# A change to a kernel

A Trainium2 kernel in raw Bass. Each change is traced through the code before it is run; then its result is given, and at the end why.

## The inputs

From the reference program:

~~~python
D_MODEL = 2048
BATCH = 1
SEQ = 256
DEPTH = 1
DEC_BATCH = 8
DEC_SEQ = 1
PAST_LEN = 256
PAGE_SIZE = 128
MIX_WIDTH = D_MODEL
ATT_WIDTH = MIX_WIDTH // 2
CONV_WIDTH = MIX_WIDTH - ATT_WIDTH
V_DIM = 128
N_ATT_HEADS = ATT_WIDTH // V_DIM
QK_HALF = V_DIM // 2
QK_DIM = 2 * QK_HALF
CONV_K = 3
N_GROUPS = 4
EXPERTS_PER_GROUP = 8
N_EXPERTS = N_GROUPS * EXPERTS_PER_GROUP
TOP_K = 2
D_EXPERT = D_MODEL // 4
MOE_BLOCK = 128
Q_BLOCK = 128
EPS = 1e-6
IN_COLS = 3 * ATT_WIDTH + 3 * CONV_WIDTH
kernel_name = "hybrid_diffattn_shortconv_hiermoe_step"
_drawn_inputs = setup_inputs
def setup_inputs(seed: int = 0) -> dict:
    key = jax.random.key(seed)
    ks = jax.random.split(key, 26)
    f32 = jnp.float32
    def nrm(k, shape, scale):
        return jax.random.normal(k, shape, f32) * scale
    n_pages = PAST_LEN // PAGE_SIZE
    n_used = DEC_BATCH * n_pages
    n_pool = n_used + max(1, n_used // 4)
    page_table = jax.random.permutation(ks[5], n_pool)[:n_used].reshape(DEC_BATCH, n_pages).astype(jnp.int32)
    return {
        "x_prompt": nrm(ks[0], (BATCH, SEQ, D_MODEL), 1.0),
        "x_sample": nrm(ks[1], (DEC_BATCH, DEC_SEQ, D_MODEL), 1.0),
        "cache_k": nrm(ks[2], (DEPTH, n_pool, PAGE_SIZE, N_ATT_HEADS, QK_DIM), 1.0),
        "cache_v": nrm(ks[3], (DEPTH, n_pool, PAGE_SIZE, N_ATT_HEADS, V_DIM), 1.0),
        "state_conv": nrm(ks[4], (DEPTH, DEC_BATCH, CONV_K - 1, CONV_WIDTH), 1.0),
        "page_table": page_table,
        "norm_mix": 1.0 + nrm(ks[6], (DEPTH, D_MODEL), 0.02),
        "w_in": nrm(ks[7], (DEPTH, D_MODEL, IN_COLS), D_MODEL ** -0.5),
        "g_q": 1.0 + nrm(ks[8], (DEPTH, QK_HALF), 0.02),
        "g_k": 1.0 + nrm(ks[9], (DEPTH, QK_HALF), 0.02),
        "lam_q1": nrm(ks[10], (DEPTH, QK_HALF), 0.1),
        "lam_k1": nrm(ks[11], (DEPTH, QK_HALF), 0.1),
        "lam_q2": nrm(ks[12], (DEPTH, QK_HALF), 0.1),
        "lam_k2": nrm(ks[13], (DEPTH, QK_HALF), 0.1),
        "g_sub": 1.0 + nrm(ks[14], (DEPTH, V_DIM), 0.02),
        "conv_w": nrm(ks[15], (DEPTH, CONV_K, CONV_WIDTH), CONV_K ** -0.5),
        "w_out": nrm(ks[16], (DEPTH, MIX_WIDTH, D_MODEL), MIX_WIDTH ** -0.5),
        "norm_ffn": 1.0 + nrm(ks[17], (DEPTH, D_MODEL), 0.02),
        "w_router_group": nrm(ks[18], (DEPTH, D_MODEL, N_GROUPS), D_MODEL ** -0.5),
        "b_router_group": nrm(ks[19], (DEPTH, N_GROUPS), 0.01),
        "w_router_expert": nrm(ks[20], (DEPTH, D_MODEL, N_EXPERTS), D_MODEL ** -0.5),
        "b_router_expert": nrm(ks[21], (DEPTH, N_EXPERTS), 0.01),
        "w_gate": nrm(ks[22], (DEPTH, N_EXPERTS, D_MODEL, D_EXPERT), D_MODEL ** -0.5),
        "w_up": nrm(ks[23], (DEPTH, N_EXPERTS, D_MODEL, D_EXPERT), D_MODEL ** -0.5),
        "w_down": nrm(ks[24], (DEPTH, N_EXPERTS, D_EXPERT, D_MODEL), D_EXPERT ** -0.5),
    }
def setup_inputs(seed=0):
    import zlib
    import numpy as np
    out = dict(_drawn_inputs(seed))
    spreads = {}
    factors = {'g_q': 3.228,
     'lam_q1': 5.193,
     'g_sub': 8.403,
     'b_router_group': 4.504,
     'b_router_expert': 26.83,
     'norm_ffn': 4.018}
    for name, (base, spread) in spreads.items():
        noise = np.random.default_rng([zlib.crc32(name.encode()), seed]).standard_normal(out[name].shape)
        drawn = base * np.exp(spread * noise) if base else spread * noise
        out[name] = __import__('jax').numpy.asarray(drawn.astype(out[name].dtype))
    for name, factor in factors.items():
        out[name] = (out[name] * factor).astype(out[name].dtype)
    return out
~~~

## The kernel

This version passes the check below. Parts that the changes do not touch are left out, as marked.

~~~python
from contextlib import ExitStack
import concourse.bass as bass
from concourse import mybir
F32 = mybir.dt.float32
I32 = mybir.dt.int32
ALU = mybir.AluOpType
ACT = mybir.ActivationFunctionType
AX = mybir.AxisListType
P = 128
D = 2048
KT = D // P
SEQ = 256
NB = 8
T = SEQ + NB
TT = 3
H = 8
HD = 128
HALF = HD // 2
ATT = H * HD
CONV = D - ATT
CT = CONV // P
PAST = 256
PAGE = 128
NPG = PAST // PAGE
GROUPS = 4
EPG = 8
NE = GROUPS * EPG
F = D // 4
FC = F // P
EPS = 1e-6
LAM_INIT = 0.8 - 0.6
FAR = -1e30
SLOTS = 8
UNIT = 4096
UC = UNIT // KT
TPU = UC // P
EG = 4
C = P // EG
NG = NE // EG
PASS_SLOTS = NE * C
MAXPASS = -(-T // C)
UPE = 6
UPG = UPE * EG
RG = 8
RE = RG + NE
FRONT = ([("q", u) for u in range(4)] + [("k", u) for u in range(4)] + [("v", u) for u in range(4)]
# ... lines 47 to 51 left out
NFRONT = len(FRONT)
COLUMN = {"q": 0, "k": ATT, "v": 2 * ATT, "B": 3 * ATT, "C": 3 * ATT + CONV, "X": 3 * ATT + 2 * CONV}
TILES = ([("q", h) for h in range(H)] + [("k", h) for h in range(H)] + [("v", h) for h in range(H)]
         + [(c, i) for i in range(CT) for c in "CXB"] + [("W", j) for j in range(KT)])
TILE_AT = {t: n for n, t in enumerate(TILES)}
BCX = 3 * H
PAGES_AT = [3, 3, 3, 3, 2, 2, 0, 0]
PAGES_BY = [sum(PAGES_AT[:i]) for i in range(CT + 1)]
NPAGES = NB * NPG
NIN = BCX + 3 * CT
HEAD0 = 2 * H + 2
SAMPLE0 = HEAD0 + 3 * H
PPU = 4
CONSTS = [("ident", P), ("ones", P), ("eps", 1), ("slope", 1), ("neg_c1", 1), ("c0", 1), ("kth", MAXPASS),
# ... lines 66 to 70 left out
NCONST = _n
NFIRST = CONST_AT["fold"][0]
LATE = [("iota", P), ("tri", P), ("group", NE), ("pad", 512 - 2 * P - NE)]
# ... lines 74 to 77 left out
SLOPES = [2.0 ** (-8.0 * (h + 1) / H) for h in range(H)]
STEPS = []
for _j in range(1, EG):
    STEPS += [(0, 0, _j - 1), (0, 1, _j - 1), (1, 0, _j - 1), (1, 1, _j - 1), (2, None, _j - 1)]
STEPS += [(0, 0, EG - 1), (0, 1, EG - 1), (1, 0, EG - 1), (2, None, EG - 1), (1, 1, EG - 1)]
NSTEPS = len(STEPS)
STEP_AT = {s: n for n, s in enumerate(STEPS)}
ADDS_BY, _n = {}, 0
for _s in STEPS:
    _n += 1 if _s[0] == 2 else 2
    ADDS_BY[_s] = _n
NADDS = _n
MIX_BANKS = {s: (6, 7) for s in STEPS}
MIX_BANKS.update({(0, 0, EG - 1): (0, 1), (1, 0, EG - 1): (2, 5), (2, None, EG - 1): (4,), (1, 1, EG - 1): (3, 6)})
Y_ORDER = ([(0, g) for g in range(4)] + [(1, g) for g in range(2)] + [None]
           + [(1, g) for g in range(2, 4)] + [(2, g) for g in range(4)])
Y_BANKS = (4, 1, 2, 0)
NY = 12
X0_BANKS = (3, 4, 5, 6)
X1_BANKS = (1, 2, 3, 4)
class Steps:
    def __init__(self, eng, sem):
        self.eng, self.sem, self.n, self.base = eng, sem, 0, 0
    def add(self, ins):
        ins.then_inc(self.sem, 1)
        self.n += 1
    def wait(self):
        self.eng.wait_ge(self.sem, self.base + self.n)
    def do(self, ins):
        self.add(ins)
        self.wait()
def build(nc, ins, outs):
    ctx = ExitStack()
    with ctx:
        def sb(name, shape, dt=F32):
            return ctx.enter_context(nc.sbuf_tensor(name, shape, dt))
        def sem(name):
            return ctx.enter_context(nc.semaphore(name))
# ... lines 116 to 124 left out
        xT_dram = nc.dram_tensor("xT_scratch", [P, KT, T], F32).ap()
        qrows_dram = nc.dram_tensor("qrows_scratch", [NB, ATT], F32).ap()
        bank = [ctx.enter_context(nc.psum_tensor(f"bank{i}", [P, 512], F32)) for i in range(8)]
        def const(name):
            a, b = CONST_AT[name]
            return consts[:, a:b]
        late0 = CONST_AT["dist"][0]
        def late(name):
            a, b = LATE_AT[name]
            return consts[:, late0 + a:late0 + b]
        ident = const("ident")
# ... lines 136 to 160 left out
        def piece(n):
            o[0] += n
            return small[:, o[0] - n:o[0]]
# ... lines 164 to 178 left out
        rms = piece(4)
# ... lines 180 to 192 left out
        sqy = [bc[:, y0 + T * i:y0 + T * i + T] for i in range(2)]
        sacc = bc[:, y0 + 2 * T:y0 + 3 * T]
# ... lines 195 to 202 left out
        logA = bc[64:64 + RE, y0 + 3500:y0 + 3500 + T]
# ... lines 204 to 214 left out
        def rt(n):
            o[0] += n
            return scratch[:, o[0] - n:o[0]].rearrange("p (t e) -> p t e", t=TT)
        def flat(n):
            o[0] += n
            return scratch[:, o[0] - n:o[0]]
# ... lines 221 to 228 left out
        both = both4[:, 0:TT * NE].rearrange("p (t e) -> p t e", t=TT)
# ... lines 230 to 292 left out
        o_rooted = sem("o_rooted")
# ... lines 294 to 305 left out
        y_squared = sem("y_squared")
        sq_added = sem("sq_added")
        y_T = sem("y_T")
        sums2 = sem("sums2")
        rms_ready = sem("rms_ready")
        h2_ready = sem("h2_ready")
# ... lines 312 to 350 left out
        def slot_of(n):
            return n % SLOTS
# ... lines 353 to 357 left out
        def arrived(eng, unit):
            s, value = front_at[unit]
            eng.wait_ge(slot_full[s], value)
        def used_wait(eng, n):
            kind, u = FRONT[n]
            if kind == "KP":
                eng.wait_ge(page_sum, PPU * (u + 1))
            elif kind == "QB":
                eng.wait_ge(page_mul, 8 * (u + 1))
            elif kind == "VP":
                eng.wait_ge(s_pv, u + 1)
            else:
                eng.wait_ge(tile_done, TILE_AT[(kind, TPU * u + TPU - 1)] + 1)
# ... lines 371 to 417 left out
            def stream_unit(g, j, i, s):
                half = i % 2
                src = (wg, wu, wd)[i // 2][bass.ds(g, 1), :, j, half * UNIT:(half + 1) * UNIT].rearrange("o p n -> p (o n)")
                sp.dma_start(ring[:, s, :], src).then_inc(slot_full[s], 16)
            def expert_used(m, it):
                j, i = divmod(m, UPE)
                if i in (0, 2):
                    sp.wait_ge(unit_used, it * (2 * EG) + (2 * j + i // 2 + 1))
                else:
                    sp.wait_ge({1: g_done, 3: u_done, 4: down_half, 5: down_done}[i], it * EG + (j + 1))
            def group(g, it):
                for j in range(EG):
                    for i in range(UPE):
                        m = j * UPE + i
                        s = slot_of(NFRONT + m)
                        expert_used(m - SLOTS, it)
                        stream_unit(g, j, i, s)
# ... lines 435 to 455 left out
            def added(step, n):
                sp.wait_ge(mix_added, every + (ADDS_BY[step] + n))
# ... lines 458 to 474 left out
        def _(pe):
# ... lines 476 to 505 left out
            def bank_free(n):
                if n < 3:
                    pe.wait_ge(xT_copied, 3 + n)
                    return
                kind, i = TILES[n - 3]
                s, value = {"q": (qk_ready, i + 1), "k": (qk_ready, H + i + 1), "v": (v_copied, i + 1),
                            "C": (c_copied, i + 1), "X": (u_ready, i + 1), "B": (conv_ready, i + 1),
                            "W": (y_copied, i + 1)}[kind]
                pe.wait_ge(s, value)
            def tile(n):
                kind, i = TILES[n]
                unit = (kind, i // TPU)
                if n == 0:
                    pe.wait_ge(w0_half, 16)
                else:
                    arrived(pe, unit)
                bank_free(n)
                w = ring[:, front_at[unit][0], :].rearrange("p (k c) -> p k c", k=KT)
                order = range(KT)
                src = hT
                if kind == "W":
                    order = [*range(H, KT), *range(H)]
                    src = cat
                for n_k, k in enumerate(order):
                    if n == 0:
                        pe.wait_ge(h_ready, k + 1)
                    if n == 0 and k == KT // 2:
                        arrived(pe, unit)
                    if kind == "W" and n_k == 0 and i == 0:
                        pe.wait_ge(conv_ready, CT)
                    if kind == "W" and n_k == H and i == 0:
                        pe.wait_ge(o_ready, H + 1)
                    m = pe.matmul(bank[n % 3][:, 0:T], w[:, k, (i % TPU) * P:(i % TPU + 1) * P], src[:, k, :],
                                  start=n_k == 0, stop=n_k == KT - 1)
                m.then_inc(tile_done, 1)
            def half_sums(t):
                pe.wait_ge(squared, t + 1)
                if t == 0:
                    pe.wait_ge(consts2_in, 16)
                if t >= 1:
                    pe.wait_ge(rooted, t)
                pe.matmul(bank[3][:, 0:T], const("blk"), sq[t % 2], start=True, stop=True).then_inc(summed, 1)
            def rows(t):
                src = qkT[:, t, :] if t < 2 * H else vT[t % 2]
                if t < 2 * H:
                    pe.wait_ge(qk_ready, t + 1)
                else:
                    pe.wait_ge(v_copied, t - 2 * H + 1)
                if t >= 1:
                    pe.wait_ge(rows_out, t)
                if t >= H:
                    for i in range(2):
                        pe.transpose(bank[4][:, i * P:i * P + P], src[:, i * P:i * P + P], ident)
                pe.transpose(bank[4][0:NB, 2 * P:3 * P], src[:, SEQ:T], ident).then_inc(rows_T, 1)
            def head_sums(h):
                pe.wait_ge(o_squared, h + 1)
                if h >= 1:
                    pe.wait_ge(o_rooted, h)
                pe.matmul(bank[3][:, 0:SEQ], const("ones"), osq, start=True, stop=True).then_inc(o_summed, 1)
            def head_scores(h):
                pe.wait_ge(qk_ready, H + h + 1)
                if h >= 1:
                    pe.wait_ge(biased, h)
                for q0, q1, b0 in ((P, SEQ, 0), (0, P, SEQ)):
                    for c in range(2):
                        half = slice(c * HALF, (c + 1) * HALF)
                        m = pe.matmul(bank[5 + c][:, b0:b0 + q1], qkT[half, h, q0:q1], qkT[half, H + h, 0:q1],
                                      start=True, stop=True)
                m.then_inc(scores, 1)
            def head_turn(h):
                pe.wait_ge(diffed, h + 1)
                if h >= 1:
                    pe.wait_ge(o_ready, h)
                pe.transpose(bank[7][:, 0:P], diff[:, 2 * P:3 * P], ident)
                pe.transpose(bank[7][:, P:2 * P], diff[:, 0:P], ident)
                pe.transpose(bank[7][:, 2 * P:3 * P], diff[:, P:2 * P], ident).then_inc(diff_T, 1)
            def head_pv(h):
                pe.wait_ge(diffT_copied, h + 1)
                pe.wait_ge(v_rows, h + 1)
                pe.matmul(bank[7][:, 0:SEQ], vrow[:, 0, h * HD:(h + 1) * HD], diffT[:, 0:SEQ], start=True, stop=False)
                pe.matmul(bank[7][:, P:SEQ], vrow[:, 1, h * HD:(h + 1) * HD], diffT[:, SEQ:SEQ + P],
                          start=False, stop=True).then_inc(pv, 1)
            def sample_rows():
                pe.wait_ge(page_sum, NPAGES)
                pe.wait_ge(biased, H)
                for g in range(NPG):
                    pe.transpose(bank[5][:, g * PAGE:(g + 1) * PAGE],
                                 keysc[:, g, :, :, :].rearrange("p c h b -> p (c h b)"), ident)
                pe.wait_ge(self_ready, 1)
                pe.matmul(bank[6][:, 0:1], selfqk, const("ones")[:, 0:1], start=True, stop=True).then_inc(s_T, 1)
            def sample_keys():
                pe.wait_ge(s_probs, 1)
                for g in range(NPG):
                    pe.matmul(bank[6][:, g * H * NB:(g + 1) * H * NB], rowsc[:, g * PAGE:(g + 1) * PAGE], const("sel"),
                              start=True, stop=True)
                pe.matmul(bank[6][:, 2 * H * NB:3 * H * NB], const("ones"), selfsel, start=True, stop=True).then_inc(s_pair, 1)
            def sample_pv():
                pe.wait_ge(s_pair_copied, 2)
# ... lines 604 to 616 left out
            def sample_pick():
                pe.wait_ge(s_pv_copied, 2)
                pe.wait_ge(o_rooted, H)
                pick = ident.rearrange("p (j r h) -> p h r j", j=4, h=H)
                for h in range(H):
                    m = pe.matmul(bank[3][:, h * NB:(h + 1) * NB], pvrows[:, h * HD:(h + 1) * HD],
                                  pick[:, h, 0:2, :], start=True, stop=True)
                m.then_inc(s_picked, 1)
            def sample_sums():
                pe.wait_ge(o_squared, H + 1)
                pe.matmul(bank[4][:, 0:H * NB], const("ones"), osq[:, 0:H * NB], start=True, stop=True).then_inc(o_summed, 1)
            for n in range(NIN):
                tile(n)
# ... lines 630 to 647 left out
                    sample_sums()
            pe.wait_ge(stash_ready, 1)
            pe.transpose(bank[5][0:(2 + NB) * CT, 0:P], stash, ident).then_inc(stash_T, 1)
            def router_products(j):
                pe.wait_ge(y_copied, j + 1)
                if j == 0:
                    pe.wait_ge(wr_ready, 1)
                    pe.wait_ge(s_whole, 1)
                to = (bank[6][0:RE, 0:T], bank[7][64:64 + RE, 0:T])[j % 2]
                pe.matmul(to, wrv[:, j, :], yT[:, j, :], start=j < 2, stop=j >= KT - 2, skip_group_check=True
                          ).then_inc(router, 1)
            turned = [0]
            def y_turn(at, ks=range(4)):
                t, g = at
                n = P if t < 2 else NB
                to = bank[Y_BANKS[turned[0] % 4]]
                if ks[0] == 0:
                    if turned[0] == 0:
                        pe.wait_ge(o_rooted, H + 1)
                    if turned[0] >= 4:
                        pe.wait_ge(h2_ready, turned[0] - 3)
                for k in ks:
                    m = pe.transpose(to[0:n, k * P:(k + 1) * P], yT[:, 4 * g + k, t * P:t * P + n], ident)
                if ks[-1] == 3:
                    m.then_inc(y_T, 1)
                    turned[0] += 1
            for j in range(KT):
                tile(TILE_AT[("W", j)])
                if j >= 2 and j % 2 == 0:
                    router_products(j - 2)
                    router_products(j - 1)
            router_products(KT - 2)
            y_turn(Y_ORDER[0], (0, 1))
            router_products(KT - 1)
            y_turn(Y_ORDER[0], (2, 3))
            pe.wait_ge(sq_added, KT - 1)
            for t in range(TT):
                n = P if t < 2 else NB
                m = pe.matmul(bank[3][0:n, P + t:P + t + 1], sacc[:, t * P:t * P + n], const("ones")[:, 0:1], start=True, stop=True)
            m.then_inc(sums2, 1)
            pe.wait_ge(logits_copied, 1)
            pe.wait_ge(stash_out, 1)
            for t in range(TT):
                n = P if t < 2 else NB
                m = pe.transpose(bank[5][0:n, t * RE:(t + 1) * RE], logitsT[:, t * P:t * P + n], ident[64:64 + RE, 64:64 + RE])
            m.then_inc(logits_T, 1)
            for at in Y_ORDER[1:]:
                if at is not None:
                    y_turn(at)
                    continue
                pe.wait_ge(assigned, 1)
                pe.wait_ge(late_in, 16)
                pe.matmul(bank[3][:, 0:4 * NE], late("tri"), both4, start=True, stop=False,
                          skip_group_check=True)
                pe.wait_ge(assigned, 2)
                pe.matmul(bank[3][:, NE:(TT + 1) * NE], const("ones"), before_.rearrange("p t e -> p (t e)"), start=False, stop=True,
                          skip_group_check=True).then_inc(ranked, 1)
            def gather(j, it):
                if it is None:
                    pe.wait_ge(h2_ready, NY)
                elif j == 0:
                    pe.wait_ge(sel_ready, it + 5)
                elif j == 1:
                    pe.wait_ge(sel_ready, it + 4)
                    pe.wait_ge(mix_added, it * NADDS + NADDS)
                for t in range(TT):
                    if it is None:
                        pe.wait_ge(sel_ready, t + 1)
                    for c in range(4):
                        cols = slice(c * 512, (c + 1) * 512)
                        if t < 2:
                            lhs, rhs = sel[:, t, j * C:(j + 1) * C], h2[:, t, cols]
                        else:
                            lhs, rhs = sel[0:NB, t, j * C:(j + 1) * C], h2s[:, cols]
                        m = pe.matmul(bank[4][c * C:(c + 1) * C, :], lhs, rhs, start=t == 0, stop=t == TT - 1, skip_group_check=True)
                m.then_inc(gathered, 1)
            def turn_rows(e):
                pe.wait_ge(xrow_copied, e)
                for m_ in range(4):
                    m = pe.transpose(bank[5][:, m_ * P:(m_ + 1) * P], xrow[:, m_ * P:(m_ + 1) * P], ident)
                m.then_inc(xe_T, 1)
            gather(0, None)
            turn_rows(1)
            pe.wait_ge(routed, 1)
            npass = pe.value_load(npass_sb[0:1, 0:1], min_val=1, max_val=MAXPASS)
            with pe.Fori(0, npass) as r:
                with pe.Fori(0, NG) as g:
                    it = r * NG + g
                    def weights(j, i):
                        m = j * UPE + i
                        s = slot_of(NFRONT + m)
                        before = sum(slot_of(NFRONT + x) == s for x in range(m + 1))
                        pe.wait_ge(slot_full[s], it * (16 * UPG // SLOTS) + (front_total[s] + 16 * before))
                        return ring[:, s, :]
                    def unit_products(j, b, i):
                        w = weights(j, 2 * b + i).rearrange("p (k f) -> p k f", f=F)
                        for x in range(8):
                            k, c = 8 * i + x, x % 4
                            m = pe.matmul(bank[b][c * C:(c + 1) * C, :], xeT[j % 2][:, (k % 4) * 4 + k // 4, :], w[:, x, :],
                                          start=i == 0 and x < 4, stop=i == 1 and x >= 4, skip_group_check=True)
                        m.then_inc((unit_used, (g_done, u_done)[b])[i], 1)
                    def fold(x, src, copied, e):
                        pe.wait_ge(copied, e + 1)
                        for c in range(FC):
                            m = pe.matmul(bank[3][:, (x * FC + c) * C:(x * FC + c + 1) * C], src[:, c::FC], const("fold"),
                                          start=True, stop=True)
                        return m
                    def down(j, i):
                        w = weights(j, 4 + i).rearrange("p (c d) -> p c d", c=FC // 2)
                        for c in range(FC // 2):
                            for n in range(4):
                                m = pe.matmul(bank[2][n * C:(n + 1) * C, :], actT[:, i * FC // 2 + c, :], w[:, c, n * 512:(n + 1) * 512],
                                              start=i == 0 and c == 0, stop=i == 1 and c == FC // 2 - 1, skip_group_check=True)
                        m.then_inc((down_half, down_done)[i], 1)
                    def adds_done(step):
                        pe.wait_ge(mix_added, it * NADDS + (NADDS + ADDS_BY[step]))
                    def mix(step):
                        t, h, j = step
                        to = MIX_BANKS[step]
                        for n in range(4) if t == 2 else (2 * h, 2 * h + 1):
                            rows_ = slice(n * C, (n + 1) * C)
                            if t == 2:
                                m = pe.matmul(bank[to[0]][rows_, :], gateT[rows_, 2, 0:C], ye[rows_, :],
                                              start=True, stop=True, skip_group_check=True)
                            else:
                                m = pe.matmul(bank[to[n % 2]][:, :], gateT[rows_, t, :], ye[rows_, :], start=True, stop=True)
                        m.then_inc(mixed, 1)
                    for j in range(EG):
                        e = it * EG + j
                        pe.wait_ge(xe_ready, e + 1)
                        if j == 0:
                            pe.wait_ge(mix_added, it * NADDS + ADDS_BY[(0, 0, EG - 1)])
                        unit_products(j, 0, 0)
                        if j >= 1:
# ... lines 782 to 790 left out
                        if j == 0:
                            pe.wait_ge(mix_added, it * NADDS + NADDS)
                        fold(0, g_sb, g_copied, e)
                        if j >= 1:
# ... lines 795 to 801 left out
                        if j == 0:
                            pe.wait_ge(gate_ready, it + 1)
                        else:
                            adds_done((1, 1, j - 1))
# ... lines 806 to 817 left out
                        down(j, 1)
                    pe.wait_ge(ye_copied, it * EG + EG)
                    adds_done((2, None, EG - 2))
                    for step in STEPS[-5:]:
                        if step == (1, 0, EG - 1):
                            pe.wait_ge(xe_ready, it * EG + (EG + 1))
                        if step == (1, 1, EG - 1):
                            adds_done((0, 1, EG - 1))
                        mix(step)
        @block.scalar
        def _(act):
            A = nc.scalar.activation
# ... lines 830 to 846 left out
            act.wait_ge(sums1_dve, 1)
            A(srstd[:, 0:3:2], ssum[:, 0:3:2], ACT.Sqrt, bias=const("eps"), scale=1.0 / D).then_inc(sqrt1, 1)
            act.wait_ge(x_in[1], 16)
            A(sqjunk4, xa[:, 1, D // 2:], ACT.Square, accum_out=ssum[:, 3:4]).then_inc(sums1, 1)
            act.wait_ge(h_T, 5)
            A(cat[:, :, SEQ:T], bank[0][:, 0:KT * NB].rearrange("p (k b) -> p k b", k=KT), ACT.Copy).then_inc(xT_copied, 1)
            act.wait_ge(sums1_dve, 3)
            A(srstd[:, 1:2], ssum[:, 1:2], ACT.Sqrt, bias=const("eps"), scale=1.0 / D).then_inc(sqrt1, 1)
            act.wait_ge(raw_T, 1)
            A(rawT, bank[7][:, 0:3 * CT + 2 * KT], ACT.Copy)
# ... lines 857 to 862 left out
            def vec(dst, src):
                act.dma_start(dst, src).then_inc(vecs_in, 16)
                n_vecs[0] += 1
# ... lines 866 to 879 left out
            def square(t):
                act.wait_ge(tile_done, t + 1)
                if t >= 2:
                    act.wait_ge(summed, t - 1)
                A(sq[t % 2], bank[t % 3][:, 0:T], ACT.Square).then_inc(squared, 1)
            def root(t):
                act.wait_ge(summed, t + 1)
                if t >= 2:
                    act.wait_ge(qk_ready, t - 1)
                A(rstd[t % 2], bank[3][:, 0:T], ACT.Sqrt, bias=const("eps")).then_inc(rooted, 1)
            def copy_v(h):
                t = 2 * H + h
                act.wait_ge(tile_done, t + 1)
                if h >= 2:
                    act.wait_ge(rows_T, t - 1)
                A(vT[t % 2], bank[t % 3][:, 0:T], ACT.Copy)
                A(vTs[:, h * NB:(h + 1) * NB], bank[t % 3][:, SEQ:T], ACT.Copy).then_inc(v_copied, 1)
# ... lines 897 to 927 left out
            def head_root(h, cols=SEQ):
                act.wait_ge(o_summed, h + 1)
                if h >= 1:
                    act.wait_ge(o_ready, h)
                A(ord_[:, 0:cols], bank[3 if h < H else 4][:, 0:cols], ACT.Sqrt, bias=const("eps"), scale=1.0 / HD).then_inc(o_rooted, 1)
            for n in range(NIN):
                if n < 2 * H:
# ... lines 935 to 950 left out
                if stage == 0 and 0 <= h < H:
                    act.wait_ge(biased, h + 1)
                    for x in range(4):
                        a, b = ((0, 256), (256, 512), (512, 640), (640, 768))[x]
                        A(prob[:, a:b], prob[:, a:b], ACT.Exp, bias=nmax[:, x:x + 1], accum_out=esum[:, x:x + 1]).then_inc(exped, 1)
                if stage == 1 and 0 <= h < H:
                    act.wait_ge(diff_T, h + 1)
# ... lines 958 to 961 left out
                if n == SAMPLE0:
                    act.wait_ge(s_biased, 1)
                    A(rowsc, rowsc, ACT.Exp, bias=nmax[:, 0:1], accum_out=esum[:, 0:1]).then_inc(s_exped, 1)
                if n == SAMPLE0 + 3:
                    act.wait_ge(s_whole, 1)
# ... lines 967 to 972 left out
            for part, ks in enumerate((slice(0, 2), slice(2, KT))):
                act.dma_start(yT[:, ks, :], xT_dram[:, ks, :]).then_inc(xT_in[part], 16)
            act.wait_ge(stash_T, 1)
            A(outrows[0:(2 + NB) * CT, :], bank[5][0:(2 + NB) * CT, 0:P], ACT.Copy).then_inc(stash_out, 1)
            act.wait_ge(stash_out, 1)
            act.dma_start(outs["conv_prompt"].rearrange("l o r (i p) -> (l o r i) p", p=P), outrows[0:2 * CT, :]
                          ).then_inc(stored[0], 16)
            for b in range(NB):
                act.dma_start(outs["conv_sample"].rearrange("l b r (i p) -> (l b) r i p", p=P)[b, 1],
                              outrows[(2 + b) * CT:(3 + b) * CT, :]).then_inc(stored[1], 16)
            for j in range(KT):
                act.wait_ge(y_copied, j + 1)
                if j >= 3:
                    act.wait_ge(sq_added, j - 2)
                A(sqy[j % 2] if j else sacc, yT[:, j, :], ACT.Square).then_inc(y_squared, 1)
            n_turned = 0
            for at in Y_ORDER:
                if at is None:
                    continue
                t, g = at
                act.wait_ge(y_T, n_turned + 1)
                n = P if t < 2 else NB
                to = (h2[:, t, :] if t < 2 else h2s).rearrange("p (k q) -> p k q", k=KT)[:, :, 32 * g:32 * g + 32]
                A(to, bank[Y_BANKS[n_turned % 4]][0:n, :].rearrange("p (q k) -> p k q", k=KT), ACT.Copy).then_inc(h2_ready, 1)
                n_turned += 1
                if n_turned == 1:
                    act.wait_ge(sums2, 1)
                    A(rms[:, 0:2], bank[3][:, P:P + 2], ACT.Sqrt, bias=const("eps"), scale=1.0 / D)
                    A(rms[0:NB, 2:3], bank[3][0:NB, P + 2:P + 3], ACT.Sqrt, bias=const("eps")[0:NB, :], scale=1.0 / D
                      ).then_inc(rms_ready, 1)
            def copy_rows(e, first=False):
                act.wait_ge(gathered, e)
                if not first:
                    act.wait_ge(xe_T, e - 1)
                A(xrow, bank[4][:, :], ACT.Copy).then_inc(xrow_copied, 1)
            copy_rows(1, True)
            act.wait_ge(stored[0], STORED[0] + 16)
            act.wait_ge(stored[1], STORED[1] + 16 * NB)
            act.wait_ge(gex_ready, 1)
            A(gex, gex, ACT.Exp).then_inc(gexed, 1)
            A(ew, ew, ACT.Exp).then_inc(gexed, 1)
            act.wait_ge(x2_zero, 1)
# ... lines 1015 to 1019 left out
            with act.Fori(0, npass) as r:
                with act.Fori(0, NG) as g:
                    it = r * NG + g
                    for j in range(EG):
# ... lines 1024 to 1027 left out
                        act.wait_ge(gate_T, e + 1)
                        act.wait_ge(mixed, it * NSTEPS + (NSTEPS + (STEP_AT[(2, None, j - 1)] + 1 if j else 0)))
                        A(gateT, bank[5][:, 0:TT * P].rearrange("p (t s) -> p t s", t=TT), ACT.Copy).then_inc(gateT_copied, 1)
                        act.wait_ge(folded, e + 1)
# ... lines 1032 to 1035 left out
        def _(dve):
            V = nc.vector
# ... lines 1038 to 1052 left out
            V.tensor_scalar(spread[:, 0, :], ident, srstd[:, 0:1], None, ALU.mult)
            V.tensor_scalar(spread[:, 2, :], ident, srstd[:, 2:3], None, ALU.mult).then_inc(spread_ready, 1)
            dve.wait_ge(sqrt1, 2)
            st.do(V.reciprocal(srstd[:, 1:2], srstd[:, 1:2]))
            V.tensor_scalar(spread[:, 1, :], ident, srstd[:, 1:2], None, ALU.mult).then_inc(spread_ready, 1)
            dve.wait_ge(factors, 1)
            V.tensor_copy(rstdB[:, 0:P], bank[5][:, 0:P]).then_inc(factors_ready, 1)
# ... lines 1060 to 1082 left out
            def normalise(t):
                r = rstd[t % 2]
                dve.wait_ge(rooted, t + 1)
                st.do(V.reciprocal(r, r))
                V.scalar_tensor_tensor(qkT[:, t, :], bank[t % 3][:, 0:T], gqk[:, t // H:t // H + 1], r,
                                       ALU.mult, ALU.mult).then_inc(qk_ready, 1)
            prev = prevT.rearrange("p (b j i) -> p b j i", b=NB, j=2)
            out = stash.rearrange("p (r i) -> p r i", i=CT)
            def page(j):
                b, g = divmod(j, NPG)
                dve.wait_ge(page_mul, j + 1)
                s, _ = front_at[("KP", j // PPU)]
                src = ring[:, s, (j % PPU) * ATT:(j % PPU + 1) * ATT].rearrange("p (h c d) -> p h c d", h=H, c=2)
                V.tensor_reduce(keysc[:, g, :, :, b].rearrange("p c h -> p h c"), src, AX.X, ALU.add).then_inc(page_sum, 1)
            def head_out(h):
                dve.wait_ge(o_rooted, h + 1)
                st.do(V.reciprocal(ord_, ord_))
                V.scalar_tensor_tensor(cat[:, h, 0:SEQ], bank[7][:, 0:SEQ], gsub[:, 1:2], ord_, ALU.mult, ALU.mult
                                       ).then_inc(o_ready, 1)
            def bias_scores(i):
# ... lines 1103 to 1108 left out
                for c in range(2):
                    st.add(V.scalar_tensor_tensor(prob[:, 512 + c * P:512 + (c + 1) * P], const("dist")[:, P:2 * P], SLOPES[i],
                                                  bank[5 + c][:, SEQ:SEQ + P], ALU.mult, ALU.add))
                st.wait()
                st.do(V.tensor_reduce(nmax[:, 0:2], prob[:, 0:512].rearrange("p (c k) -> p c k", c=2), AX.X, ALU.max, negate=True))
                V.tensor_reduce(nmax[:, 2:4], prob[:, 512:768].rearrange("p (c k) -> p c k", c=2), AX.X, ALU.max, negate=True
                                ).then_inc(biased, 1)
            def difference(i):
                dve.wait_ge(exped, 4 * (i + 1))
                if i >= 1:
                    dve.wait_ge(diff_T, i)
                st.do(V.reciprocal(rsum, esum))
                st.do(V.tensor_scalar(rsum[:, 1:2], rsum[:, 1:2], lamv[:, 3:4], None, ALU.mult))
                st.do(V.tensor_scalar(rsum[:, 3:4], rsum[:, 3:4], lamv[:, 3:4], None, ALU.mult))
                st.add(V.tensor_scalar(diff[:, 0:256], prob[:, 0:256], rsum[:, 0:1], None, ALU.mult))
                st.do(V.tensor_scalar(diff[:, 256:384], prob[:, 512:640], rsum[:, 2:3], None, ALU.mult))
                st.add(V.scalar_tensor_tensor(diff[:, 0:256], prob[:, 256:512], rsum[:, 1:2], diff[:, 0:256], ALU.mult, ALU.add))
                V.scalar_tensor_tensor(diff[:, 256:384], prob[:, 640:768], rsum[:, 3:4], diff[:, 256:384], ALU.mult, ALU.add
                                       ).then_inc(diffed, 1)
# ... lines 1128 to 1140 left out
            def conv_output(i):
                n = BCX + 3 * i + 2
                dve.wait_ge(tile_done, n + 1)
                if i == 3:
                    for x in range(2):
                        dve.wait_ge(stored[x], STORED[x])
                V.tensor_tensor(cat[:, CT + i, :], conv, bank[n % 3][:, 0:T], ALU.mult).then_inc(conv_ready, 1)
            def self_scores():
                st.do(V.memset(selfqk, 0.0))
                for c in range(2):
                    q = slice(c * HALF, (c + 1) * HALF)
                    ins_ = V.tensor_tensor(selfqk[q, c * H * NB:(c + 1) * H * NB].rearrange("p (h b) -> p h b", h=H),
                                           qkT[q, 0:H, SEQ:T], qkT[q, H:2 * H, SEQ:T], ALU.mult)
                    if c == 0:
                        st.do(ins_)
                    else:
                        ins_.then_inc(self_ready, 1)
            def sample_max():
                dve.wait_ge(s_T, 1)
                st.add(V.scalar_tensor_tensor(rowsc[:, 0:PAST], const("kpos"), const("slope"), bank[5][:, 0:PAST], ALU.mult, ALU.add))
                st.do(V.tensor_copy(rowsc[:, PAST:PAST + 1], bank[6][:, 0:1]))
                V.tensor_reduce(nmax[:, 0:1], rowsc, AX.X, ALU.max, negate=True).then_inc(s_biased, 1)
                dve.wait_ge(s_exped, 1)
                st.do(V.reciprocal(rsum[:, 0:1], esum[:, 0:1]))
                st.do(V.tensor_tensor(rsum[:, 0:1], rsum[:, 0:1], lamv[:, 0:1], ALU.mult))
                st.do(V.tensor_scalar(rowsc, rowsc, rsum[:, 0:1], None, ALU.mult))
                V.tensor_scalar(selfsel, const("sel"), rowsc[:, PAST:PAST + 1], None, ALU.mult).then_inc(s_probs, 1)
                st.do(V.memset(pairw, 0.0))
            def sample_weights():
                dve.wait_ge(s_pair, 1)
                st.add(V.tensor_tensor(selfsel, bank[6][:, 2 * H * NB:3 * H * NB], vTs, ALU.mult))
                w = bank[6][:, 0:2 * H * NB].rearrange("p (g h b) -> p g h b", g=NPG, h=H)
                for r in range(2):
                    V.tensor_copy(pairw[:, :, 4 * r:4 * r + 4, r * H:(r + 1) * H].rearrange("p g b h -> p g h b"),
                                  w[:, :, :, 4 * r:4 * r + 4]).then_inc(s_pair_copied, 1)
            def sample_copy():
                for x in range(2):
                    dve.wait_ge(stored[x], STORED[x])
                dve.wait_ge(s_pv, NB // 2)
                for half in range(2):
                    V.tensor_copy(pvrows[:, half * 512:(half + 1) * 512], bank[4 + half][:, :]).then_inc(s_pv_copied, 1)
            def sample_whole():
                dve.wait_ge(s_picked, 1)
                st.wait()
                V.tensor_tensor(osamp[:, 0:H * NB], selfsel, bank[3][:, 0:H * NB], ALU.add).then_inc(s_whole, 1)
            for n in range(NIN):
# ... lines 1187 to 1216 left out
            dve.wait_ge(conv_ready, CT)
            st.wait()
            V.tensor_copy(lamv[:, 1:2], lamv[:, 0:1]).then_inc(stash_ready, 1)
            dve.wait_ge(o_rooted, H + 1)
            st.do(V.reciprocal(ord_[:, 0:H * NB], ord_[:, 0:H * NB]))
            V.scalar_tensor_tensor(cat[:, 0:H, SEQ:T], osamp.rearrange("p (h b) -> p h b", h=H), gsub[:, 1:2],
# ... lines 1223 to 1226 left out
            st.add(V.memset(rms, 1.0))
            def add_squares(j):
                dve.wait_ge(y_squared, j + 1)
                if j >= 2:
                    dve.wait_ge(sq_added, j - 1)
                V.tensor_tensor(sacc, sacc, sqy[j % 2], ALU.add).then_inc(sq_added, 1)
            for j in range(KT):
                n = TILE_AT[("W", j)]
                if j >= 2:
                    add_squares(j - 1)
                dve.wait_ge(tile_done, n + 1)
                if j in (0, 2):
                    dve.wait_ge(xT_in[j // 2], 16)
                V.tensor_tensor(yT[:, j, :], yT[:, j, :], bank[n % 3][:, 0:T], ALU.add).then_inc(y_copied, 1)
            dve.wait_ge(router, KT - 1)
            st.add(V.tensor_copy(logA, bank[6][0:RE, 0:T]))
            add_squares(KT - 1)
            st.wait()
            dve.wait_ge(router, KT)
            V.tensor_tensor(logitsT, logA, bank[7][64:64 + RE, 0:T], ALU.add).then_inc(logits_copied, 1)
            def rows_of(x, n):
                return x.unsqueeze(1).to_broadcast([P, TT, n])
            dve.wait_ge(late_in, 16)
            dve.wait_ge(wr_in, 64)
            dve.wait_ge(logits_T, 1)
            dve.wait_ge(rms_ready, 1)
            for t in range(TT):
                n = P if t < 2 else NB
                st.add(V.scalar_tensor_tensor(logits[0:n, t, :], rbias[0:n, :], rms[0:n, t:t + 1],
                                              bank[5][0:n, t * RE:(t + 1) * RE], ALU.mult, ALU.add))
            st.wait()
            def top(x, best, idx):
                for t in range(TT):
                    st.add(V.max(best[:, t, :], x[:, t, :]))
                st.wait()
                for t in range(TT):
                    st.add(V.max_index(idx[:, t, :], best[:, t, :], x[:, t, :]))
                st.wait()
            lg, le = logits[:, :, 0:GROUPS], logits[:, :, RG:]
            top(logits[:, :, 0:RG], gtop, gidx)
            st.do(V.tensor_tensor(mask, rows_of(late("group"), NE), gidx[:, :, 0:1].to_broadcast([P, TT, NE]), ALU.not_equal))
# ... lines 1268 to 1273 left out
            for t in range(TT):
# ... lines 1275 to 1279 left out
                else:
                    ins_.then_inc(assigned, 1)
            st.wait()
            dve.wait_ge(assigned, 1)
            st.add(V.tensor_copy(before_[:, 0, :], both[:, 0, :]))
# ... lines 1285 to 1302 left out
            def select(a, b, each):
                for t in range(TT):
                    st.add(V.tensor_scalar(second[t][:, a:b], iota[:, a:b], pos2[:, t:t + 1], None, ALU.is_equal))
                    st.do(V.tensor_scalar(sel[:, t, a:b], iota[:, a:b], pos1[:, t:t + 1], srstd[:, t:t + 1], ALU.is_equal, ALU.mult))
                    ins_ = V.scalar_tensor_tensor(sel[:, t, a:b], second[t][:, a:b], srstd[:, t:t + 1], sel[:, t, a:b],
                                                  ALU.mult, ALU.add)
                    if each or t == TT - 1:
                        ins_.then_inc(sel_ready, 1)
                    else:
                        st.add(ins_)
            def gain(e, j):
                dve.wait_ge(xe_T, e)
                V.tensor_tensor(xeT[j % 2].rearrange("p (m c) s -> p m c s", m=4),
                                bank[5][:, :].rearrange("p (m c s) -> p m c s", m=4, c=4),
                                gffn.rearrange("p (c m) -> p m c", c=4).unsqueeze(3).to_broadcast([P, 4, 4, C]), ALU.mult
                                ).then_inc(xe_ready, 1)
# ... lines 1319 to 1336 left out
            with dve.Fori(0, npass) as r:
                with dve.Fori(0, NG) as g:
                    it = r * NG + g
                    st.base = it * LOOP_STEPS
                    for t in range(TT):
                        st.add(V.tensor_scalar(gate[:, t, :], iota, pos1[:, t:t + 1], w1[:, t:t + 1], ALU.is_equal, ALU.mult))
                    st.wait()
                    for t in range(TT):
                        ins_ = V.scalar_tensor_tensor(gate[:, t, :], second[t], w2[:, t:t + 1], gate[:, t, :], ALU.mult, ALU.add)
                        if t < TT - 1:
                            st.add(ins_)
                        else:
                            ins_.then_inc(gate_ready, 1)
                    st.wait()
                    dve.wait_ge(gate_ready, it + 1)
                    st.do(V.tensor_scalar(pos, pos, -float(P), None, ALU.add))
                    def mix_adds(step):
                        t, h, j = step
                        to = MIX_BANKS[step]
                        dve.wait_ge(mixed, it * NSTEPS + (NSTEPS + STEP_AT[step] + 1))
                        if t == 2:
                            V.tensor_tensor(xa[:, 2, 0:512], xa[:, 2, 0:512], bank[to[0]][:, :], ALU.add).then_inc(mix_added, 1)
                        else:
                            for n in (2 * h, 2 * h + 1):
                                cols = slice(n * 512, (n + 1) * 512)
                                V.tensor_tensor(xa[:, t, cols], xa[:, t, cols], bank[to[n % 2]][:, :], ALU.add).then_inc(mix_added, 1)
# ... lines 1363 to 1384 left out
        def _(pool):
            G = nc.gpsimd
# ... lines 1387 to 1390 left out
            def multiply_page(j):
                b = j // NPG
                if j % PPU == 0:
                    arrived(pool, ("KP", j // PPU))
                if b % 4 == 0 and j % NPG == 0:
                    arrived(pool, ("QB", b // 4))
                s, _ = front_at[("KP", j // PPU)]
                sq_, _ = front_at[("QB", b // 4)]
                kp = ring[:, s, (j % PPU) * ATT:(j % PPU + 1) * ATT]
                G.tensor_tensor(kp, kp, ring[:, sq_, (b % 4) * ATT:(b % 4 + 1) * ATT], ALU.mult).then_inc(page_mul, 1)
# ... lines 1401 to 1428 left out
VECS = 10
STORED = (32 * H, 32 * H)
LOOP_STEPS = (2 * TT - 1) + 1 + (3 * TT - 1)
def _constants():
    import numpy as np
    c = np.zeros((P, NCONST), np.float32)
    def put(name, x):
        a, b = CONST_AT[name]
        c[:, a:b] = x
# ... lines 1438 to 1440 left out
    put("fold", np.tile(np.eye(C), (EG, 1)))
    put("blk", np.kron(np.eye(2), np.ones((HALF, HALF))) / HALF)
    put("sel", np.tile(np.eye(H * NB), (2, 1)))
# ... lines 1444 to 1446 left out
    put("slope", np.tile(np.repeat(SLOPES, NB), 2)[:, None])
# ... lines 1448 to 1452 left out
    def put_late(name, x):
        a, b = LATE_AT[name]
        late[:, a:b] = x
# ... lines 1456 to 1459 left out
_OUTS = [("y_prompt", (1, SEQ, D)), ("y_sample", (NB, 1, D)), ("k_prompt", (1, 1, SEQ, H, HD)),
         ("v_prompt", (1, 1, SEQ, H, HD)), ("conv_prompt", (1, 1, 2, CONV)), ("k_sample", (1, NB, 1, H, HD)),
         ("v_sample", (1, NB, 1, H, HD)), ("conv_sample", (1, NB, 2, CONV))]
def kernel(**inputs):
    import numpy as np
    import concourse.bacc as bacc
    from concourse.bass_utils import run_bass_kernel_spmd
    nc = bacc.Bacc("TRN2", target_bir_lowering=False, num_devices=1)
    arrays = {name: np.ascontiguousarray(a) for name, a in {**inputs, **_constants()}.items()}
    ins = {name: nc.dram_tensor(f"in_{name}", a.shape, mybir.dt.from_np(a.dtype), kind="ExternalInput").ap()
           for name, a in arrays.items()}
    outs = {name: nc.dram_tensor(f"out_{name}", shape, F32, kind="ExternalOutput").ap() for name, shape in _OUTS}
    build(nc, ins, outs)
    r = run_bass_kernel_spmd(nc, [{f"in_{name}": a for name, a in arrays.items()}], core_ids=[0])
    return tuple(r.results[0][f"out_{name}"] for name, _ in _OUTS)
~~~

## The check

Each version is built for the chip and then run in the instruction-level simulator with its race detector on. The run must end, and the outputs must be finite and agree with the reference within bounds. A version can fail by a data race, a semaphore race, a deadlock, NaN or inf, wrong values, a read of memory that it has not written, or a refusal by the build. The simulator fills memory that was never written with NaN and refuses most reads of bytes that still belong to an earlier tile. The race detector takes semaphore waits and drains, with what follows from them, as order. Queue order serves between TensorE's matmuls and transposes, except in the row-tile case below; on another engine it does not order a compute instruction's write after an earlier compute instruction's read, whatever the distance. It also counts as data races, when nothing orders them, two engines on one PSUM bank and 32-partition quadrant, reads included; two matmuls from different row tiles of one tiling mode into one bank and quadrant; and two Pool instructions in which different Q7 cores both read or both write the same 16 partitions, the cores being counted from each operand's start partition. A wait on an engine's compute instruction covers its earlier compute instructions. Most reads of SBUF or PSUM bytes last written under another tensor's name are refused, padding included.

## Change 1, to the kernel above

~~~diff
--- before.py
+++ after.py
@@ -89,8 +89,7 @@
 NADDS = _n
 MIX_BANKS = {s: (6, 7) for s in STEPS}
 MIX_BANKS.update({(0, 0, EG - 1): (0, 1), (1, 0, EG - 1): (2, 5), (2, None, EG - 1): (4,), (1, 1, EG - 1): (3, 6)})
-Y_ORDER = ([(0, g) for g in range(4)] + [(1, g) for g in range(2)] + [None]
-           + [(1, g) for g in range(2, 4)] + [(2, g) for g in range(4)])
+Y_ORDER = [(0, g) for g in range(4)] + [(1, g) for g in range(4)] + [(2, 0), (2, 1), None, (2, 2), (2, 3)]
 Y_BANKS = (4, 1, 2, 0)
 NY = 12
 X0_BANKS = (3, 4, 5, 6)
@@ -657,41 +656,45 @@
                 pe.matmul(to, wrv[:, j, :], yT[:, j, :], start=j < 2, stop=j >= KT - 2, skip_group_check=True
                           ).then_inc(router, 1)
             turned = [0]
-            def y_turn(at, ks=range(4)):
+            def y_turn(at):
                 t, g = at
                 n = P if t < 2 else NB
                 to = bank[Y_BANKS[turned[0] % 4]]
-                if ks[0] == 0:
-                    if turned[0] == 0:
-                        pe.wait_ge(o_rooted, H + 1)
-                    if turned[0] >= 4:
-                        pe.wait_ge(h2_ready, turned[0] - 3)
-                for k in ks:
+                if turned[0] == 0:
+                    pe.wait_ge(o_rooted, H + 1)
+                if turned[0] >= 4:
+                    pe.wait_ge(h2_ready, turned[0] - 3)
+                for k in range(4):
                     m = pe.transpose(to[0:n, k * P:(k + 1) * P], yT[:, 4 * g + k, t * P:t * P + n], ident)
-                if ks[-1] == 3:
-                    m.then_inc(y_T, 1)
-                    turned[0] += 1
+                m.then_inc(y_T, 1)
+                turned[0] += 1
             for j in range(KT):
                 tile(TILE_AT[("W", j)])
                 if j >= 2 and j % 2 == 0:
                     router_products(j - 2)
                     router_products(j - 1)
+            def sum_squares(of, last):
+                for t in range(TT):
+                    n = P if t < 2 else NB
+                    m = pe.matmul(bank[3][0:n, P + t:P + t + 1], of[:, t * P:t * P + n], const("ones")[:, 0:1],
+                                  start=not last, stop=last, skip_group_check=True)
+                return m
+            def keep_busy(n):
+                for _ in range(n):
+                    pe.matmul(bank[7][:, 0:P], ident, ident, start=True, stop=True)
             router_products(KT - 2)
-            y_turn(Y_ORDER[0], (0, 1))
             router_products(KT - 1)
-            y_turn(Y_ORDER[0], (2, 3))
-            pe.wait_ge(sq_added, KT - 1)
-            for t in range(TT):
-                n = P if t < 2 else NB
-                m = pe.matmul(bank[3][0:n, P + t:P + t + 1], sacc[:, t * P:t * P + n], const("ones")[:, 0:1], start=True, stop=True)
-            m.then_inc(sums2, 1)
+            pe.wait_ge(sq_added, KT - 2)
+            sum_squares(sacc, False)
+            pe.wait_ge(y_squared, KT)
+            sum_squares(sqy[(KT - 1) % 2], True).then_inc(sums2, 1)
             pe.wait_ge(logits_copied, 1)
             pe.wait_ge(stash_out, 1)
             for t in range(TT):
                 n = P if t < 2 else NB
                 m = pe.transpose(bank[5][0:n, t * RE:(t + 1) * RE], logitsT[:, t * P:t * P + n], ident[64:64 + RE, 64:64 + RE])
             m.then_inc(logits_T, 1)
-            for at in Y_ORDER[1:]:
+            for at in Y_ORDER:
                 if at is not None:
                     y_turn(at)
                     continue
@@ -703,9 +706,7 @@
                 pe.matmul(bank[3][:, NE:(TT + 1) * NE], const("ones"), before_.rearrange("p t e -> p (t e)"), start=False, stop=True,
                           skip_group_check=True).then_inc(ranked, 1)
             def gather(j, it):
-                if it is None:
-                    pe.wait_ge(h2_ready, NY)
-                elif j == 0:
+                if j == 0 and it is not None:
                     pe.wait_ge(sel_ready, it + 5)
                 elif j == 1:
                     pe.wait_ge(sel_ready, it + 4)
@@ -713,6 +714,10 @@
                 for t in range(TT):
                     if it is None:
                         pe.wait_ge(sel_ready, t + 1)
+                        if t == 0:
+                            pe.wait_ge(h2_ready, 8)
+                        if t == 2:
+                            pe.wait_ge(h2_ready, NY)
                     for c in range(4):
                         cols = slice(c * 512, (c + 1) * 512)
                         if t < 2:
@@ -726,8 +731,11 @@
                 for m_ in range(4):
                     m = pe.transpose(bank[5][:, m_ * P:(m_ + 1) * P], xrow[:, m_ * P:(m_ + 1) * P], ident)
                 m.then_inc(xe_T, 1)
+            keep_busy(4)
             gather(0, None)
+            keep_busy(2)
             turn_rows(1)
+            keep_busy(2)
             pe.wait_ge(routed, 1)
             npass = pe.value_load(npass_sb[0:1, 0:1], min_val=1, max_val=MAXPASS)
             with pe.Fori(0, npass) as r:
@@ -985,6 +993,9 @@
                 if j >= 3:
                     act.wait_ge(sq_added, j - 2)
                 A(sqy[j % 2] if j else sacc, yT[:, j, :], ACT.Square).then_inc(y_squared, 1)
+            act.wait_ge(sums2, 1)
+            A(rms[:, 0:2], bank[3][:, P:P + 2], ACT.Sqrt, bias=const("eps"), scale=1.0 / D).then_inc(rms_ready, 1)
+            A(rms[0:NB, 2:3], bank[3][0:NB, P + 2:P + 3], ACT.Sqrt, bias=const("eps")[0:NB, :], scale=1.0 / D).then_inc(rms_ready, 1)
             n_turned = 0
             for at in Y_ORDER:
                 if at is None:
@@ -995,11 +1006,6 @@
                 to = (h2[:, t, :] if t < 2 else h2s).rearrange("p (k q) -> p k q", k=KT)[:, :, 32 * g:32 * g + 32]
                 A(to, bank[Y_BANKS[n_turned % 4]][0:n, :].rearrange("p (q k) -> p k q", k=KT), ACT.Copy).then_inc(h2_ready, 1)
                 n_turned += 1
-                if n_turned == 1:
-                    act.wait_ge(sums2, 1)
-                    A(rms[:, 0:2], bank[3][:, P:P + 2], ACT.Sqrt, bias=const("eps"), scale=1.0 / D)
-                    A(rms[0:NB, 2:3], bank[3][0:NB, P + 2:P + 3], ACT.Sqrt, bias=const("eps")[0:NB, :], scale=1.0 / D
-                      ).then_inc(rms_ready, 1)
             def copy_rows(e, first=False):
                 act.wait_ge(gathered, e)
                 if not first:
@@ -1239,9 +1245,7 @@
                     dve.wait_ge(xT_in[j // 2], 16)
                 V.tensor_tensor(yT[:, j, :], yT[:, j, :], bank[n % 3][:, 0:T], ALU.add).then_inc(y_copied, 1)
             dve.wait_ge(router, KT - 1)
-            st.add(V.tensor_copy(logA, bank[6][0:RE, 0:T]))
-            add_squares(KT - 1)
-            st.wait()
+            st.do(V.tensor_copy(logA, bank[6][0:RE, 0:T]))
             dve.wait_ge(router, KT)
             V.tensor_tensor(logitsT, logA, bank[7][64:64 + RE, 0:T], ALU.add).then_inc(logits_copied, 1)
             def rows_of(x, n):
@@ -1252,6 +1256,8 @@
             dve.wait_ge(rms_ready, 1)
             for t in range(TT):
                 n = P if t < 2 else NB
+                if t == 2:
+                    dve.wait_ge(rms_ready, 2)
                 st.add(V.scalar_tensor_tensor(logits[0:n, t, :], rbias[0:n, :], rms[0:n, t:t + 1],
                                               bank[5][0:n, t * RE:(t + 1) * RE], ALU.mult, ALU.add))
             st.wait()
~~~

### Trace

1. The hunks, in order.
- `Y_ORDER`: all twelve turns reordered, `None` (the ranking matmuls into `bank[3]`) now after (2,1), at position 10.
- `y_turn`: loses `ks`; same waits on `o_rooted`, `h2_ready`; increments `y_T`.
- New `sum_squares` (bank[3], columns 128..130, `start=not last`) and `keep_busy` (bank[7], columns 0:128). The early `y_turn` calls go. Waits become `sq_added >= 14` and `y_squared >= 16`; `sums2` follows the second pass.
- PE loop runs over the whole `Y_ORDER`.
- `gather`: the wait `h2_ready >= NY` is split into 8 at t=0 and 12 at t=2.
- `keep_busy(4)`, `(2)`, `(2)` around `gather(0, None)` and `turn_rows(1)`.
- ACT: the two Sqrt into `rms` move ahead of the copy loop; each increments `rms_ready`.
- DVE: `add_squares(KT - 1)` removed; `logA` copy under `st.do`; a wait `rms_ready >= 2` at t=2.

2. Counts on `sq_added` and `y_squared`. DVE runs `add_squares(j - 1)` for j=2..15, that is add_squares(1..14): 14 increments. PE waits for `KT - 2` = 14, reachable, and after it `sacc` holds squares 0..14. ACT's last wait is j=15: `sq_added >= 13`, reachable. ACT increments `y_squared` for j=0..15, 16 in all; PE waits 16 before reading `sqy[1]`, which j=15 writes (15 % 2 = 1). The earlier content of `sqy[1]` (j=13) was read by add_squares(13), the 13th increment, which ACT's wait covers. Both reads are ordered.

3. `sum_squares` run by hand. Is the second pass an accumulation on all three columns? First pass, `last=False`, so `start=True` on every matmul:
- t=0: `bank[3][0:128, 128:129]`, all four quadrants. Clears the bank's bits on quadrants 0-3, writes column 128, sets its bit.
- t=1: `bank[3][0:128, 129:130]`. Clears the whole bank again on quadrants 0-3, so column 128 loses its bit; sets column 129.
- t=2: `bank[3][0:8, 130:131]`, quadrant 0 only. Clears quadrant 0, so column 129 loses its bit on partitions 0-31; sets column 130.

The Trainium skill, "PSUM — Partial Sum Buffer", states that a first matmul clears the written-bits of the whole 2 KiB bank on each quadrant it writes, that a later matmul without the flag overwrites where the bit is clear, and that two open groups in one bank and quadrant each using the flag give wrong sums with no error.

Second pass, `start=False`:
- t=0: column 128, bit clear on all 128 partitions: overwritten with the sum over `sqy[1]` only.
- t=1: column 129: overwritten on partitions 0-31, accumulated on 32-127.
- t=2: column 130: bit set, accumulated, correct.

`skip_group_check=True` is passed on every one of these matmuls, so the simulator's group check is switched off for them, and it follows the bits. Tokens 0-127 and 128-159 get the sum of squares of k-tile 15 alone, 128 of 2048 channels.

4. Consequence. `A(rms[:, 0:2], bank[3][:, P:P + 2], ACT.Sqrt, bias=eps, scale=1.0 / D)` gives about sqrt(1/16) = 0.25 of the right value for 160 of 256 prompt tokens. The sum is positive and finite, so no NaN comes from the root. The printed use is `logits = rbias * rms + bank[5]`, so the bias weight in the routing is a quarter of what it should be; with `b_router_expert` at about 0.27 spread this changes expert choices. The lines that turn `rms` into the FFN row scale and gate weights (1285 to 1302) are left out and are not guessed at. The printed use alone carries a wrong `rms` into the routing of `y_prompt`. Could a fourfold scale overflow an Exp? The inputs of `gex` and `ew` are built in omitted lines; logits with `norm_ffn` near 4 are of order 4, and four times the top-to-bottom spread stays mostly below the fp32 Exp limit of 88 even with an unfavourable sign, so finite values are expected.

5. bank[3] ordering. Before `sum_squares`: the last earlier reader is DVE `sample_whole` (`s_whole`), and `router_products(0)` waits `s_whole >= 1`; ACT's `head_root` reads are covered by `o_rooted >= H` in `sample_pick`. After: ACT's two Sqrt read bank[3], and the ranking matmul writes `bank[3][:, 0:128]` in the same bank. It waits `assigned >= 1`, which DVE increments after its waits `rms_ready >= 1` and `>= 2`. In addition turn 4 waits `h2_ready >= 1`, an ACT instruction after both Sqrt. Closed twice.

6. `rms` and `rms_ready`. `V.memset(rms, 1.0)` precedes the DVE `y_copied` increments that ACT waits on, and a wait covers the engine's earlier instructions. The value 1 comes from the first Sqrt (columns 0:2, used at t=0,1), the value 2 from the second (column 2, used at t=2), both from one engine in queue order. Each read has its wait.

7. `y_turn` with its moved first call. Reads `yT[:, 0..15]`: `router_products(15)` has waited `y_copied >= 16`. Banks cycle 4, 1, 2, 0. Banks 0-2 were last read by the DVE adds behind `y_copied`, covered by the same wait; bank 4 by `head_root(H)`, covered by `o_rooted >= 9`. Turn 4 reuses bank 4 after `h2_ready >= 1`, turn 11 reuses bank 0 after `h2_ready >= 8` (turn 7's copy). Correct pairing.

8. Deadlock? PE: `sums2` needs 14 and 16 from step 2, none depending on later PE work. ACT waits `sums2`, then `y_T`. DVE needs `logits_T` and `rms_ready`, both issued before PE's wait on `assigned`. PE turns 0-9 need `h2_ready` up to 6, produced from `y_T` up to 6. Turns 10-11 follow the ranking; `sel_ready` needs `ranked`, already issued. No cycle in the printed lines.

9. `gather(0, None)`. t=0 writes bank 4 after `h2_ready >= 8`. Turn 8 uses `Y_BANKS[0]` = bank 4 and its copy is increment 9, so 8 does not cover it. But turn 11 only waited 8 as well. Is ACT's read of bank 4 (turn 8) ordered before the gather's write? PE's waits before it: `h2_ready >= 8`, `sel_ready >= 1`, `assigned`, `late_in`. ACT's ninth copy is covered only if one of these, such as DVE's `sel_ready`, follows that copy's own increment or an ACT increment issued after it. ACT's next increments are `xrow_copied` (needs `gathered`) and `gexed`, which come after `copy_rows(1, True)`, so after the gather. DVE cannot wait on these before `sel_ready` 1 without a deadlock. Only an unprinted wait on `h2_ready` could cover it, and `h2_ready` has no printed DVE waiter; DVE does not touch `h2` in printed lines. So the matmul into `bank[4][0:32, :]` at t=0, c=0 is unordered with ACT's read of `bank[4][0:8, :]` for turn (2,0): same bytes, quadrant 0. The old `pe.wait_ge(h2_ready, NY)` closed this; now it stands only at t=2. A data race.

10. `keep_busy` on bank 7: last reader is DVE's `logitsT` add, covered by `logits_copied >= 1`. Later readers wait on `mixed`. Ordered.

11. Weighing. Two faults. The wrong sums of step 3 are certain but raise no error and show only at the final comparison. The unordered write to bank 4 in step 9 is judged by the detector on semaphore order, regardless of timing, and stops the run earlier. Its one escape is an omitted wait, which the printed semaphore uses do not suggest; in that case wrong values follow. The forecast is a data race on bank 4.

Verdict before the run: it fails with a data race (chance of passing: 2 in 100).

### Result

The version failed with a data race.

~~~text
PsumBankConflict: PSUM bank conflict (core 0): PE WRITE(bank4) and the earlier Activation READ(bank4) both use PSUM bank 4, partitions 0-31, and nothing orders them: the earlier instruction is Activation instruction #259 and engine PE is only synchronized with Activation instructions through #258.
Prior Instruction I-3736 : ACT Activation wait:S[y_T]>=9 out=[dt.float32@bc_set+4224:[[8448, 8], [128, 16], [1, 32]]] in=[dt.float32@bank4_set:[[512, 8], [1, 16], [16, 32]], 0, 1, 0] func=ActivationFunctionType.Copy  update:S[h2_ready]++1
Current Instruction I-2628 :  PE Matmult wait:S[h2_ready]>=8 out=[dt.float32@bank4_set:[[512, 32], [1, 512]]] in=[dt.float32@cat_set:[[4224, 128], [1, 512]], dt.float32@bc_set+6272:[[8448, 128], [1, 32]]] start_tensor_calc=True stop_tensor_calc=False tile_size=(128, 32) tile_position=(0, 0) 
~~~

## Trying a fix

Step 9 found it. I-2628 is the first matmul of `gather(0, None)`, behind `h2_ready` >= 8. I-3736 is the ninth copy, behind `y_T` >= 9, still reading bank 4, partitions 0-31. The wait must count 9. Step 3's wrong sums also need mending: one `start` for the bank.

~~~diff
--- before.py
+++ after.py
@@ -678,5 +678,5 @@
                     n = P if t < 2 else NB
                     m = pe.matmul(bank[3][0:n, P + t:P + t + 1], of[:, t * P:t * P + n], const("ones")[:, 0:1],
-                                  start=not last, stop=last, skip_group_check=True)
+                                  start=not last and t == 0, stop=last, skip_group_check=True)
                 return m
             def keep_busy(n):
@@ -716,5 +716,5 @@
                         pe.wait_ge(sel_ready, t + 1)
                         if t == 0:
-                            pe.wait_ge(h2_ready, 8)
+                            pe.wait_ge(h2_ready, 9)
                         if t == 2:
                             pe.wait_ge(h2_ready, NY)
~~~

The ninth copy needs only `y_T` >= 9, issued before the gather, so count 9 orders bank 4 without a cycle; 12 still guards `h2s`. The t=0 matmul spans all four quadrants and clears the bits of bank 3 once. Columns 129 and 130 are then overwritten, and the second pass adds everywhere. What remains is a race that the first stop hid, likely in left-out lines reusing `sqy` or `sacc`. That risk is smaller than the case for passing. Chance of passing: 84 in 100.

The patched version passed the check.

The run confirms the two edits together, not the `start` edit alone; it was not run on a chip. The patch cures both faults, giving up only the gather's overlap with the ninth copy. "Partitions 0-31" is the quadrant in conflict: the copy reads `[0:n, :]` with n = 8, partitions 0-7. The forecast's further race, guessed in left-out lines, did not show.

## Why change 1 failed

The rule that decides the case is in the message and in the Trainium skill, "PSUM — Partial Sum Buffer": two engines must not use one bank and 32-partition quadrant unordered. In the original kernel `pe.wait_ge(h2_ready, NY)` at the head of `gather` covered all twelve copies; the change kept it at t == 2 only. On a chip nothing in the failing version would hold the gather behind that copy: an overlap raises a collision error and mostly gives wrong reads, and an early write replaces data bound for `h2s`; how often the timing allows it was not measured.

The trace in hindsight. Step 9 decided it. It left open an unprinted wait covering ACT's copy; the message shows there is none. One sentence of step 9 is wrong as written: ACT's next increments after the ninth copy are `h2_ready` 10 to 12, and `xrow_copied` and `gexed` come only after them; the conclusion stands, since nothing waits for those counts before the matmul at t == 0. Step 1's "all twelve turns reordered" is also wrong: the twelve turns keep their order, and only `None` moves, from after (1,1) to after (2,1); the bank of each turn is unchanged. Step 4's overflow estimate, with "logits ... of order 4", was a guess resting on left-out lines, and stays unsettled. The second fault, step 3's repeated `start=True` in `sum_squares`, follows from the PSUM page, but the first run stopped at the race and the patched version mends both, so its wrong values never reached the final comparison.

To carry over. When one wait on a counting semaphore is split into smaller, earlier waits, list everything the old value protected: the data read and also the PSUM bank about to be written. Map each count to its bank in the rotation and wait for the last copy out of that bank.
